# A change to a kernel

A Trainium2 kernel in raw Bass. Each change is traced through the code before it is run; then its result is given, and at the end why.

## The inputs

From the reference program:

~~~python
D_MODEL = 1024
BATCH = 1
SEQ = 512
DEPTH = 2
CHUNK = 64
HEAD_DIM = 64
A_HEADS = 8
A_LEFT_CHUNKS = 8
A_BAND = (A_LEFT_CHUNKS + 1) * CHUNK
REL_CLIP = 128
A_WIDTH = A_HEADS * HEAD_DIM
B_HEADS = 8
B_KV_HEADS = 2
B_WINDOW = 128
B_LEFT_CHUNKS = B_WINDOW // CHUNK - 1
B_BAND = (B_LEFT_CHUNKS + 1) * CHUNK
B_WIDTH = B_HEADS * HEAD_DIM
B_KV_WIDTH = B_KV_HEADS * HEAD_DIM
N_BRANCHES = 2
IN_COLS = 3 * A_WIDTH + B_WIDTH + 2 * B_KV_WIDTH + N_BRANCHES * D_MODEL
D_FF = 2816
N_EXPERTS = 8
TOP_K = 2
D_FF_EXPERT = 1408
N_DENSE = (DEPTH + 1) // 2
N_MOE = DEPTH // 2
EPS = 1e-6
NEG_INF = -1e30
kernel_name = "hybrid_chunk_relpos_swa_sink_moe"
_drawn_inputs = setup_inputs
def setup_inputs(seed: int = 0) -> dict:
    key = jax.random.key(seed)
    ks = jax.random.split(key, 20)
    def nrm(k, shape, scale):
        return jax.random.normal(k, shape, jnp.float32) * scale
    return {
        "x": nrm(ks[0], (BATCH, SEQ, D_MODEL), 1.0),
        "norm_mix": 1.0 + nrm(ks[1], (DEPTH, D_MODEL), 0.05),
        "w_in": nrm(ks[2], (DEPTH, D_MODEL, IN_COLS), D_MODEL ** -0.5),
        "b_gate": nrm(ks[3], (DEPTH, N_BRANCHES * D_MODEL), 0.1),
        "rel_bias": nrm(ks[4], (DEPTH, A_HEADS, 2 * REL_CLIP + 1), 0.1),
        "sinks": nrm(ks[5], (DEPTH, B_HEADS), 0.5),
        "w_branch_a": nrm(ks[6], (DEPTH, A_WIDTH, D_MODEL), A_WIDTH ** -0.5),
        "w_branch_b": nrm(ks[7], (DEPTH, B_WIDTH, D_MODEL), B_WIDTH ** -0.5),
        "w_out": nrm(ks[8], (DEPTH, D_MODEL, D_MODEL), D_MODEL ** -0.5),
        "norm_ffn": 1.0 + nrm(ks[9], (DEPTH, D_MODEL), 0.05),
        "ffn_w_gate": nrm(ks[10], (N_DENSE, D_MODEL, D_FF), D_MODEL ** -0.5),
        "ffn_w_up": nrm(ks[11], (N_DENSE, D_MODEL, D_FF), D_MODEL ** -0.5),
        "ffn_w_down": nrm(ks[12], (N_DENSE, D_FF, D_MODEL), D_FF ** -0.5),
        "w_router": nrm(ks[13], (N_MOE, D_MODEL, N_EXPERTS), D_MODEL ** -0.5),
        "moe_w_gate": nrm(ks[14], (N_MOE, N_EXPERTS, D_MODEL, D_FF_EXPERT), D_MODEL ** -0.5),
        "moe_w_up": nrm(ks[15], (N_MOE, N_EXPERTS, D_MODEL, D_FF_EXPERT), D_MODEL ** -0.5),
        "moe_w_down": nrm(ks[16], (N_MOE, N_EXPERTS, D_FF_EXPERT, D_MODEL), D_FF_EXPERT ** -0.5),
        "norm_final": 1.0 + nrm(ks[17], (D_MODEL,), 0.05),
    }
def setup_inputs(seed=0):
    import zlib
    import numpy as np
    out = dict(_drawn_inputs(seed))
    spreads = {}
    factors = {'b_gate': 3.989, 'rel_bias': 2.921, 'sinks': 3.804}
    for name, (base, spread) in spreads.items():
        noise = np.random.default_rng([zlib.crc32(name.encode()), seed]).standard_normal(out[name].shape)
        drawn = base * np.exp(spread * noise) if base else spread * noise
        out[name] = __import__('jax').numpy.asarray(drawn.astype(out[name].dtype))
    for name, factor in factors.items():
        out[name] = (out[name] * factor).astype(out[name].dtype)
    return out
~~~

## The kernel

This version passes the check below. Parts that the changes do not touch are left out, as marked.

~~~python
from contextlib import ExitStack
import concourse.bass as bass
from concourse import mybir
F32 = mybir.dt.float32
F32R = mybir.dt.float32r
BF16 = mybir.dt.bfloat16
U32 = mybir.dt.uint32
I32 = mybir.dt.int32
ALU = mybir.AluOpType
ACT = mybir.ActivationFunctionType
AX = mybir.AxisListType
P = 128
D = 1024
T = 512
DEPTH = 2
KD = D // P
TT = T // P
# ... lines 18 to 26 left out
UNIT = 8 * P
RAW = 4
SPL = 2
# ... lines 30 to 34 left out
N_MIX = U_OUT + N_OUT
# ... lines 36 to 42 left out
PT_BLOCKS = 10
U_ROUTER = MIX_START[1] + N_MIX
EXPERTS = 8
# ... lines 46 to 53 stand in the diff
ROUNDS = -(-T // CAP)
LISTS = ROUNDS * EXPERTS * SLOTS
PAD_H, PAD_Y = T, 2 * T
LOOP_SLOT = 16
def build_kernel(nc, xT, g_mix, w_in, b_gate, rel_ext, sinks, w_a, w_b, w_out, g_ffn, w_gu, w_down, w_router,
                 moe_gu, moe_down, g_ffn_row, g_final_row, out):
    ctx = ExitStack()
    with ctx:
        def sb(name, shape, dt=F32, where=ctx):
            return where.enter_context(nc.sbuf_tensor(name, shape, dt))
        def sem(name):
            return ctx.enter_context(nc.semaphore(name))
# ... lines 66 to 77 left out
        xs = sb("xs", [P, KD, T], F32, dense)
# ... lines 79 to 107 left out
        bg = sb("bg", [P, DEPTH, N_GATE], F32, attn)
# ... lines 109 to 113 left out
        silu = sb("silu", [P, 2, T], F32, ffn)
        act = sb("act", [P, 2, T], F32, ffn)
        ffn.close()
# ... lines 117 to 125 stand in the diff
        picks = sb("picks", [P, TT, EXPERTS], BF16, routed)
        before = sb("before", [P, P], BF16, routed)
        all_ones = sb("all_ones", [P, P], BF16, routed)
        spot = sb("spot", [P, 10, 2 * TT], F32, routed)
        entry = sb("entry", [P, 2 * TT, 2], F32, routed)
        zeros = sb("zeros", [1, D], F32, routed)
        numbers = sb("numbers", [P, P], F32, routed)
        in_column = sb("in_column", [P, 2 * TT, LISTS], F32, routed)
        row_hit = sb("row_hit", [P, 2 * TT, P], F32R, routed)
        entry_hit = sb("entry_hit", [P, 2 * TT, LISTS, 2], F32R, routed)
        lists = sb("lists", [P, LISTS, 2], U32, routed)
        last_row = sb("last_row", [P, SLOTS, TT], F32, routed)
        last_gate = sb("last_gate", [P, TT], F32, routed)
        tile_base = sb("tile_base", [P, TT], F32, routed)
        counts = sb("counts", [P, EXPERTS], I32, routed)
        most = sb("most", [P, 1], I32, routed)
# ... lines 142 to 148 stand in the diff
        xt_both = sb("xt_both", [P, KD, P], F32R, expert)
        m_silu = sb("m_silu", [P, SLOTS, T], F32, expert)
        m_act = sb("m_act", [P, SLOTS, T], F32, expert)
        at_hi = sb("at_hi", [P, KFE, P], F32R, expert)
        at_lo = sb("at_lo", [P, KFE, P], F32R, expert)
# ... lines 154 to 167 stand in the diff
        y_more = nc.dram_tensor("y_more", [2 * T, D], F32, kind="Internal").ap()
        ps = ctx.enter_context(nc.psum_tensor("ps", [P, 8, T], F32))
        S_BANK, T_BANK, O_BANK, SUM_BANK = 2, 4, 6, 7
# ... lines 171 to 195 left out
        m_full = [sem(f"m_full{i}") for i in range(M_RAW)]
        m_hi_ready, m_lo_ready, m_done = sem("m_hi_ready"), sem("m_lo_ready"), sem("m_done")
        rows_turned, rows_copied = sem("rows_turned"), sem("rows_copied")
# ... lines 199 to 205 left out
        zero_row_sent, h_row_sent = sem("zero_row_sent"), sem("h_row_sent")
# ... lines 207 to 213 left out
        stage_free = sem("stage_free")
        moe_done = sem("moe_done")
        rel_copied = [sem("rel_copied0"), sem("rel_copied1")]
# ... lines 217 to 223 stand in the diff
            for c, nb in enumerate(CHUNKS):
# ... lines 225 to 238 stand in the diff
                return gf_row[:, k * T:(k + 1) * T]
            n = MIX_START[DEPTH - 1] + U_OUT + 5 + (k - 2) // 2
            return raw[:, n % RAW, k % 2 * T:(k % 2 + 1) * T]
        H32_AT = ((0,), (1,), (), (), (2,), (3,), (4, 5, 6), (7,))
        def router_parts():
            of = w_hi[:, U_ROUTER % SPL, :].rearrange("p (k c) -> p k c", c=P)
            return of[:, :, 0:EXPERTS], of[:, :, EXPERTS:2 * EXPERTS]
        router_raw = raw[:, U_ROUTER % RAW, :].rearrange("p (k c) -> p k c", c=P)[:, :, 0:EXPERTS]
        FIRST_LOADS = ((0, 1), (2, 3), (4,), (5,), (6,))
        TURN_LATER = 2
        TURN_LAST, TURN_X = DOWN0 + 2, (DOWN0 + 4, DOWN0 + 7)
# ... lines 250 to 256 stand in the diff
        ZERO_PIECES = 8
        OUT_PIECES = ((0, 0, D), (1, 0, D), (2, 0, D), (3, 0, T), (3, T, D))
        MORE_SEC = (ROUNDS - 1) * EXPERTS
        TURN_BANKS = (0, 4)
        T_MOVES = 2 * len(CHUNKS) + 1
        def parts_of(hi, lo, both, sl, c0, c1):
            if sl == 0:
                return hi[:, c0:c1, :], lo[:, c0:c1, :]
            return both[:, c0:c1, 0:TAIL], both[:, c0:c1, TAIL:P]
# ... lines 266 to 287 left out
                return [(0, 2, 2, 2), (1, 4, 2, 2), (2, 6, 2, 2), (3, 9, 3, 1)]
            return [(2, 4, 2, 2), (1, 2, 2, 1), (3, 7, 3, 1)]
        def split_of(n, c0, c1):
# ... lines 291 to 297 stand in the diff
            return (0, 4, 6)[t % 3]
        def unit_bank(u):
            return UNIT_BANKS[u % 4] if u < N_PROJ else u % 2
# ... lines 301 to 319 left out
        def _(sp):
            def load(n, src):
                if n >= RAW:
                    sp.wait_ge(lo_ready, n - RAW + 1)
                sp.dma_start(raw[:, n % RAW, 0:src.shape[1]], src).then_inc(raw_full[n % RAW], 16)
            def expert_unit(e, u):
# ... lines 326 to 332 stand in the diff
            sp.dma_start(gains[:, 0:DEPTH, :], g_mix).then_inc(gains_in, 16)
            load_x(0)
# ... lines 335 to 341 left out
            sp.dma_start(bg[:], b_gate).then_inc(small_in, 16)
            for layer in range(DEPTH):
                sp.dma_start(sink[:, layer, :], bass.AP(tensor=sinks.tensor, offset=layer * HEADS, ap=[[0, P], [1, HEADS]])).then_inc(small_in, 16)
                sp.dma_start(far[:, layer, :], bass.AP(tensor=rel_ext.tensor, offset=layer * HEADS * 384,
                                                       ap=[[0, P], [384, HEADS]]), allow_slow_non_contiguous=True).then_inc(small_in, 16)
            for layer in range(DEPTH):
                n = MIX_START[layer]
                for u in range(0 if layer else RAW, U_BR):
# ... lines 350 to 354 left out
                    if n + u == RAW:
                        sp.dma_start(gains[:, DEPTH:2 * DEPTH, :], g_ffn).then_inc(gains_in, 16)
                for j, (which, i) in enumerate(BRANCHES):
                    load(n + U_BR + j, (w_a, w_b)[which][layer, i])
                for u in range(N_OUT):
                    load(n + U_OUT + u, w_out[layer, u])
                    if layer == DEPTH - 1 and u >= 3:
                        if u == 3:
                            sp.wait_ge(unit_done, n + U_OUT)
                        for v in FIRST_LOADS[u - 3]:
                            expert_unit(0, v)
                if layer == 0:
                    for u in range(N_GU):
                        load(FFN_START + u, w_gu[u])
                        if u % 2 and u // 2 < 2 * ZERO_PIECES:
                            q = u // 2
                            sp.dma_start((y_dram, y_more)[q % 2].rearrange("(q p) d -> q p d", p=P)[q // 2].rearrange("p (r c) -> p r c", c=2 * P),
                                         bias_t[:, 0:1, 0:2 * P].to_broadcast([P, D // (2 * P), 2 * P])).then_inc(zero_sent, 16)
# ... lines 373 to 376 left out
            def weights(first, sections):
                with sp.Fori(0, sections) as i:
                    own, following = i % EXPERTS, (i + 1) % EXPERTS
                    for u in range(M_UNITS):
                        sp.wait_ge(m_lo_ready, i * M_UNITS + (first * M_UNITS + u + 1))
                        expert_unit(own if u + M_RAW < M_UNITS else following, u + M_RAW)
            for t in range(TT):
                sp.wait_ge(rows_copied, t + 1)
# ... lines 385 to 402 stand in the diff
                    if j == 0:
                        sp.wait_ge(pool_out, 1)
                    else:
                        sp.wait_ge(dve_out, j)
                    sp.dma_start(out[t * P:(t + 1) * P, c0:c1], x_rows[:, t, c0:c1] if t else first_out).then_inc(out_sent, 16)
# ... lines 408 to 420 stand in the diff
            sp.wait_ge(out_sent, 16 * len(OUT_PIECES))
        @block.gpsimd
        def _(pool):
# ... lines 424 to 427 left out
            pool.memset(mean_of[:], 1.0 / D).then_inc(basics, 1)
# ... lines 429 to 450 left out
            def gate_lo(layer, g, half):
                n = MIX_START[layer] + U_GATE + g + 2
                c0, c1 = half * UNIT // 2, (half + 1) * UNIT // 2
# ... lines 454 to 601 left out
            for sl in range(SLOTS):
                pool.wait_ge(xg_in[sl], 16 * (N_SEC + 2))
            pool.wait_ge(rows_in, 16)
            def first_rows():
                pool.wait_ge(mixed, 1)
                pool.tensor_tensor(first_out, x_rows[:, 0, :], gf_row[:], ALU.mult).then_inc(scaled, 1)
                pool.wait_ge(scaled, 1)
                pool.wait_ge(inv_ready, 1)
                pool.tensor_scalar(first_out, first_out, r1[:, 6, 0:1], None, ALU.mult).then_inc(pool_out, 1)
            with pool.If(pool.value_load(most[0:1, 0:1], min_val=0, max_val=T) > CAP):
                moves(N_SEC, MORE_SEC, y_more)
                for sl in range(SLOTS):
                    pool.wait_ge(y_sent[sl], 16 * (N_SEC + MORE_SEC - 1))
                    pool.wait_ge(xg_in[sl], 16 * (N_SEC + MORE_SEC + 2))
# ... lines 616 to 620 left out
        def _(act_):
            A = act_
            def split_hi(n, cols=UNIT):
# ... lines 624 to 626 left out
                A.activation(split_of(n, 0, cols)[0], raw[:, n % RAW, 0:cols], ACT.Copy).then_inc(hi_ready, 1)
# ... lines 628 to 645 left out
            def rows_copy(q):
                t = q % TT
                A.wait_ge(rows_turned, q + 1)
                rows = ps[:, x_bank(q):x_bank(q) + 2, :].rearrange("p b c -> p (b c)")
                if q < TT:
                    A.activation(h_rows[:, t, :], rows, ACT.Copy, scale=rinv[:, 3, t:t + 1]).then_inc(rows_copied, 1)
                else:
                    A.activation(x_rows[:, t, :], rows, ACT.Copy).then_inc(rows_copied, 1)
# ... lines 654 to 660 stand in the diff
                    A.wait_ge(x_in[k], 16)
                    if k == 0:
                        A.wait_ge(gains_in, 16)
# ... lines 664 to 667 left out
                A.activation(h_hi[:, k, :], xs[:, k, :], ACT.Copy, scale=gains[:, gain_of(j), k:k + 1]).then_inc(h_hi_ready, 1)
            def spread_rms(j):
                A.wait_ge(rinv_spread, j + 1)
                A.activation(rms_inv[:], ps[:, SUM_BANK, :], ACT.Copy).then_inc(rms_ready, 1)
# ... lines 672 to 684 left out
            for layer in range(DEPTH):
# ... lines 686 to 705 left out
                def v_copy(u):
                    i = layer * N_V + u
                    A.wait_ge(vT_turned, i + 1)
                    A.activation(v_both[:, :, 2 * u:2 * (u + 1), 0:HD],
                                 ps[:, T_BANK + i % 2, :].rearrange("p (t h c) -> p t h c", h=2, c=HD),
                                 ACT.Copy).then_inc(v_hi_ready, 1)
# ... lines 712 to 724 left out
                for tick in range(STEPS + 6):
                    if 2 <= tick < STEPS + 2:
# ... lines 727 to 732 left out
                        A.activation(pT_hi[:, own_blocks(tick - 2), :],
                                     ps[:, T_BANK + s % 2, 0:st["nk"]].rearrange("p (b c) -> p b c", c=P),
                                     ACT.Copy).then_inc(pT_hi_ready, 1)
# ... lines 736 to 755 left out
                    if tick >= 8 and tick % 4 == 0:
# ... lines 757 to 761 left out
                        A.activation(y_other[r:r + HD, :], ps[HD - r:P - r, O_BANK + hh % 2, :], ACT.Copy).then_inc(y_moved, 1)
# ... lines 763 to 766 left out
                A.activation(y_tiles(2 * HEADS - 1)[0][r:r + HD, :], y_sum[r:r + HD, :], ACT.Copy).then_inc(y_hi_ready, 1)
                for j, (which, i) in enumerate(BRANCHES):
                    A.wait_ge(unit_done, n + j + 1)
                    split_hi(n + j + 2)
                    for mm in range(2 if which else 0):
                        m = layer * KD + 2 * i + mm
                        A.wait_ge(merged32, m + 1)
                        A.activation(merged[:, 2 * (2 * i + mm), :], term(mm, 0), ACT.Copy, scale=0.5).then_inc(merged_hi, 1)
                last = n0 + N_MIX
                warm_root()
                for u in range(N_OUT):
                    n = n0 + U_OUT + u
                    A.wait_ge(unit_done, n + 1)
                    if layer == DEPTH - 1 and n + 2 == last:
                        A.wait_ge(raw_full[last % RAW], 16 * (last // RAW + 1))
                        A.wait_ge(unit_done, last - SPL + 1)
                        A.activation(router_parts()[0], router_raw, ACT.Copy).then_inc(hi_ready, 1)
                    elif layer == 0 or n + 2 < last:
# ... lines 785 to 791 stand in the diff
                            if k >= 2 and k % 2 == 0:
                                A.wait_ge(lo_ready, n0 + U_OUT + 5 + (k - 2) // 2 + 1)
                            A.activation(h32(k), xs[:, k, :], ACT.Copy, scale=gains[:, gain_of(norm_i + 1), k:k + 1]).then_inc(h32_ready, 1)
                if layer == 0:
# ... lines 796 to 798 left out
                    for u in range(N_GU):
# ... lines 800 to 807 left out
                        else:
                            A.wait_ge(act_ready, f + 1)
                            A.activation(a_hi[:, f, :], act[:, f % 2, :], ACT.Copy).then_inc(a_hi_ready, 1)
# ... lines 811 to 824 left out
            A.activation(logits_T, ps[0:2 * EXPERTS, LOGIT_BANK, :], ACT.Copy).then_inc(logits_ready, 1)
# ... lines 826 to 828 left out
                rows_copy(q)
            A.wait_ge(gap_ready, 1)
# ... lines 831 to 836 stand in the diff
                    A.activation(parts_of(xt_hi, xt_lo, xt_both, sl, 4 * hb, 4 * hb + 4)[0],
                                 used_columns(ps[:, TURN_BANKS[sl] + hb, :].rearrange("p (k c) -> p k c", c=P), sl), ACT.Copy).then_inc(xt_hi_ready, 1)
            turned_x(0, 0)
            turned_x(0, 1)
            def section(i, first, slots, last=False):
                def moved(half, of):
                    A.activation(m_other[:, half, 0:of.shape[1]], of, ACT.Copy).then_inc(tail_moved, 1)
                def last_high(sl):
                    for half in range(2):
                        A.activation(last_parts[sl][0][:, half * T:(half + 1) * T], ps[:, Y_BANKS[sl] + half, :],
# ... lines 847 to 853 stand in the diff
                    v = u + M_SPL
                    if not last or v < M_UNITS:
                        expert_hi(i * (16 * (M_UNITS // M_RAW)) + 16 * (first * (M_UNITS // M_RAW) + v // M_RAW + 1), v)
                    for c in range(len(CHUNKS)):
                        w = CHUNKS[c] * P
                        if u == CHUNK_END[c]["gate"]:
                            if slots > 1:
# ... lines 861 to 864 left out
                            A.activation(m_silu[:, 0, 0:w], ps[:, 0, 0:w], ACT.Silu).then_inc(m_silu_ready, SLOTS // slots)
                            if slots > 1:
                                A.wait_ge(tail_summed, i * len(CHUNKS) + (len(CHUNKS) * first + c + 1))
# ... lines 868 to 871 left out
                    if u in TURNED_AT:
                        c = TURNED_AT[u]
                        nb = CHUNKS[c]
                        for sl in range(slots):
                            A.wait_ge(at_turned, i * 6 + (6 * first + SLOTS + 2 * c + sl + 1))
                            A.activation(parts_of(at_hi, at_lo, at_both, sl, 4 * c, 4 * c + nb)[0],
                                         used_columns(ps[:, 4 + sl, 0:nb * P].rearrange("p (k c) -> p k c", c=P), sl),
                                         ACT.Copy).then_inc(at_hi_ready, SLOTS // slots)
                    if u in TURN_X:
                        turned_x(i * 4 + 4 * (first + 1), TURN_X.index(u))
                if last:
                    last_high(slots - 1)
                    A.sem_inc(tail_moved, 1 if slots > 1 else T_MOVES)
                    return
                A.wait_ge(stage_free, i * SLOTS + (SLOTS * first + 1))
                A.activation(y_stage[:, 0, :], ps[:, Y_BANKS[0]:Y_BANKS[0] + 2, :].rearrange("p b c -> p (b c)"),
                             ACT.Copy).then_inc(y_copied, SLOTS // slots)
                if slots > 1:
                    A.activation(m_other[:].rearrange("p b c -> p (b c)"),
                                 ps[TAIL:P, Y_BANKS[1]:Y_BANKS[1] + 2, :].rearrange("p b c -> p (b c)"),
                                 ACT.Copy).then_inc(tail_moved, 1)
                else:
                    A.sem_inc(tail_moved, T_MOVES)
            def norm_rows():
                warm_root()
                A.wait_ge(stage_free, SLOTS * N_SEC)
                for t in range(TT):
                    A.wait_ge(mixed, t + 1)
                    A.activation(y_stage[:, t % 2, :], x_rows[:, t, :], ACT.Square, accum_out=r1[:, 8, t:t + 1]).then_inc(sq_ready, 1)
                    A.wait_ge(sq_ready, t + 1)
                    A.activation(r1[:, 9, t:t + 1], r1[:, 8, t:t + 1], ACT.Sqrt, scale=1.0 / D, bias=eps[:, 0:1]).then_inc(root_ready, 1)
# ... lines 903 to 919 left out
            with A.Else():
# ... lines 921 to 923 left out
                with A.Else():
                    section(0, LAST, SLOTS, last=True)
                    norm_rows()
        @block.vector
        def _(V):
            def split_lo(n, cols=UNIT):
                V.wait_ge(hi_ready, n + 1)
                hi, lo = split_of(n, 0, cols)
                V.tensor_tensor(lo, raw[:, n % RAW, 0:cols], hi.bitcast(F32), ALU.subtract).then_inc(lo_ready, 1)
# ... lines 933 to 940 stand in the diff
                V.wait_ge(squared, i + 1)
                if k == 0:
# ... lines 943 to 948 left out
            def h_split_lo(i):
                j, k = i // KD, i % KD
                V.wait_ge(h_hi_ready, i + 1)
                V.scalar_tensor_tensor(out=h_lo[:, k, :], in0=xs[:, k, :], scalar=gains[:, gain_of(j), k:k + 1],
                                       in1=h_hi[:, k, :].bitcast(F32), op0=ALU.mult, op1=ALU.subtract).then_inc(h_lo_ready, 1)
# ... lines 954 to 981 left out
            for layer in range(DEPTH):
# ... lines 983 to 1096 left out
                def merge_lo(i, mm):
                    m = layer * KD + 2 * i + mm
                    V.wait_ge(merged_hi, m + 1)
                    V.scalar_tensor_tensor(out=merged[:, 2 * (2 * i + mm) + 1, :], in0=term(mm, 0), scalar=0.5,
                                           in1=merged[:, 2 * (2 * i + mm), :].bitcast(F32), op0=ALU.mult,
                                           op1=ALU.subtract).then_inc(merged_lo, 1)
# ... lines 1103 to 1117 left out
                last = n0 + N_MIX
                for u in range(N_OUT):
                    n = n0 + U_OUT + u
                    if layer == DEPTH - 1 and n + 2 == last:
                        V.wait_ge(hi_ready, last + 1)
                        V.tensor_tensor(router_parts()[1], router_raw, router_parts()[0].bitcast(F32), ALU.subtract).then_inc(lo_ready, 1)
                    elif layer == 0 or n + 2 < last:
                        split_lo(n + 2)
                    V.wait_ge(unit_done, n + 1)
# ... lines 1127 to 1133 stand in the diff
                    split_lo(FFN_START + 2)
                    V.wait_ge(rms_ready, norm_i + 2)
                    for u in range(N_GU):
# ... lines 1137 to 1192 left out
            V.tensor_tensor(r1[:, 2, :], r1[:, 1, :], r1[:, 0, :], ALU.subtract).then_inc(gap_ready, 1)
            rank, col, row, past1, past2, past3, past4, tails, rounds, col0 = (spot[:, j, :] for j in range(10))
# ... lines 1195 to 1217 left out
            V.wait_ge(rows_turned, TT)
            for c in range(2):
                mine = slice(c * TT, (c + 1) * TT)
                entries(c, 0, SOON)
                V.tensor_tensor(row_hit[:, mine, :], numbers[:].unsqueeze(1).to_broadcast([P, TT, P]),
                                row[:, mine].unsqueeze(2).to_broadcast([P, TT, P]), ALU.is_equal).then_inc(places_ready, 1)
# ... lines 1224 to 1235 left out
            link(V.tensor_scalar(r1[:, 2, :], r1[:, 3, :], 1.0, None, ALU.add))
            link(V.reciprocal(r1[:, 4, :], r1[:, 2, :]))
            link(V.tensor_tensor(r1[:, 5, :], r1[:, 4, :], r1[:, 3, :], ALU.mult))
            V.wait_ge(lists_summed, 2)
            later = ps[:, 3, 0:2 * (LISTS - SOON)].rearrange("p (c i) -> p c i", i=2)
# ... lines 1241 to 1246 stand in the diff
            V.tensor_tensor(last_row[TAIL:P, 1, :], tile_base[0:TAIL, :], tail_row, ALU.add)
            V.tensor_tensor(r1[:, 10, :], first_[:, :, LAST], r1[:, 4, :], ALU.mult)
            link(V.tensor_tensor(r1[:, 11, :], second[:, :, LAST], r1[:, 5, :], ALU.mult))
            V.tensor_tensor(last_gate[:], r1[:, 10, :], r1[:, 11, :], ALU.add)
# ... lines 1251 to 1256 left out
                    V.wait_ge(xt_hi_ready, done + (2 * sl + hb + 1))
                    hi, lo = parts_of(xt_hi, xt_lo, xt_both, sl, 4 * hb, 4 * hb + 4)
                    lo_of(lo, used_columns(ps[:, TURN_BANKS[sl] + hb, :].rearrange("p (k c) -> p k c", c=P), sl), hi).then_inc(xt_lo_ready, 1)
# ... lines 1260 to 1270 stand in the diff
                for u in range(M_UNITS):
                    for c in range(len(CHUNKS)):
                        w = CHUNKS[c] * P
                        if u == CHUNK_END[c]["gate"] and slots > 1:
# ... lines 1275 to 1277 left out
                        if u == CHUNK_END[c]["up"]:
                            V.wait_ge(m_done, i * M_UNITS + (first * M_UNITS + u + 1))
                            V.wait_ge(m_silu_ready, i * 6 + (6 * first + SLOTS + 2 * c + 1))
                            V.wait_ge(at_turned, i * 6 + (6 * first + 2 * c + 1))
                            V.tensor_tensor(m_act[:, 0, 0:w], m_silu[:, 0, 0:w], ps[:, 2, 0:w],
                                            ALU.mult).then_inc(m_act_ready, SLOTS // slots)
                            if slots > 1:
# ... lines 1285 to 1288 left out
                                V.wait_ge(tail_up, i * len(CHUNKS) + (len(CHUNKS) * first + c + 1))
# ... lines 1290 to 1297 left out
                    if u in TURNED_AT:
                        c = TURNED_AT[u]
                        nb = CHUNKS[c]
                        for sl in range(slots):
                            V.wait_ge(at_hi_ready, i * 6 + (6 * first + 2 * c + sl + 1))
                            hi, lo = parts_of(at_hi, at_lo, at_both, sl, 4 * c, 4 * c + nb)
                            lo_of(lo, used_columns(ps[:, 4 + sl, 0:nb * P].rearrange("p (k c) -> p k c", c=P), sl),
                                  hi).then_inc(at_lo_ready, SLOTS // slots)
                    if u in TURN_X:
                        turned_x(i * 4 + 4 * (first + 1), TURN_X.index(u))
                if last:
                    for sl in range(slots):
                        for half in range(2):
                            V.wait_ge(last_hi, 2 * sl + half + 1)
                            hi, lo = (part[:, half * T:(half + 1) * T] for part in last_parts[sl])
                            lo_of(lo, ps[:, Y_BANKS[sl] + half, :], hi).then_inc(last_lo, 1 if slots > 1 else SLOTS)
                    if slots == 1:
                        V.sem_inc(tail_summed, len(CHUNKS))
                        V.sem_inc(tail_up, len(CHUNKS))
# ... lines 1317 to 1332 left out
            def finish(j):
                t, c0, c1 = OUT_PIECES[j]
# ... lines 1335 to 1390 left out
        def _(E):
            def unit_ready(n):
                E.wait_ge(lo_ready, n + 1)
            def tile_products(n, i, bank, hi, lo, first, final):
                wh, wl = split_of(n, i * P, (i + 1) * P)
# ... lines 1396 to 1469 left out
            for layer in range(DEPTH):
# ... lines 1471 to 1519 left out
                for tick in range(STEPS + 4):
# ... lines 1521 to 1558 left out
                    if 4 <= tick:
                        pair, half = (tick - 4) // 2, tick % 2
# ... lines 1561 to 1563 left out
                        products = pair_products(pair)
# ... lines 1565 to 1613 left out
                if layer == 0:
# ... lines 1615 to 1622 left out
                    for u in range(N_DOWN):
                        n = FFN_START + N_GU + u
                        m, part = u // 3, u % 3
# ... lines 1626 to 1685 left out
            turn_rows(1, 16)
            E.wait_ge(tail_clear, 1)
            def passes(first, sections, always_both):
# ... lines 1689 to 1695 stand in the diff
                            E.matmul(out, hi[:, x, :], wh, start=start, stop=False)
                            E.matmul(out, hi[:, x, :], wl, start=False, stop=False)
                            return E.matmul(out, lo[:, x, :], wh, start=False, stop=stop)
                        def turn_act(c):
                            for sl in range(SLOTS):
                                E.wait_ge(m_act_ready, i * 6 + (6 * first + SLOTS + 2 * c + sl + 1))
                                E.wait_ge(at_lo_ready, i * 6 + (6 * first + 2 * c + sl + 1))
                                if sl < slots:
# ... lines 1704 to 1710 left out
                        for u, (what, c, j, cols) in enumerate(UNITS):
# ... lines 1712 to 1714 left out
                            E.wait_ge(m_lo_ready, i * M_UNITS + (first * M_UNITS + u + 1))
                            if what != "down":
                                if j == 0 and c:
                                    E.wait_ge(m_silu_ready if what == "gate" else m_act_ready, i * 6 + (6 * first + SLOTS + 2 * c))
                                if j == 0 and not c and what == "up":
                                    E.wait_ge(y_copied, i * SLOTS + (SLOTS * first + SLOTS))
                                for sl in range(slots):
                                    if u == 0 and sl:
                                        E.wait_ge(xt_lo_ready, i * 4 + (4 * first + 4))
                                    for k in (2 * j, 2 * j + 1):
                                        mm = products(ps[:, (0 if what == "gate" else 2) + sl, 0:w], xt_hi, xt_lo, xt_both, sl, k,
                                                      u, (k % 2) * w, w, k == 0, k == KD - 1)
                                mm.then_inc(m_done, 1)
# ... lines 1728 to 1751 stand in the diff
                                if u in TURN_X:
                                    if u == TURN_X[0]:
                                        E.wait_ge(m_silu_ready, i * 6 + (6 * first + SLOTS + 2 * len(CHUNKS)))
                                    else:
                                        E.wait_ge(at_lo_ready, i * 6 + (6 * first + SLOTS + 2 * len(CHUNKS)))
# ... lines 1757 to 1765 left out
            def place_last(slots):
                E.wait_ge(last_rows_ready, 1)
                E.wait_ge(xt_lo_ready, 4 * (N_SEC + 1))
                if slots == 1:
                    keep_warm(6, PLACE_BANKS[1])
                for t, sl in PLACE_ORDER[slots - 1]:
                    for half in range(2):
                        if t == 0:
                            E.wait_ge(last_lo, 2 * sl + half + 1 if slots > 1 else SLOTS * (half + 1))
# ... lines 1775 to 1786 left out
def host_layout(i):
# ... lines 1788 to 1790 left out
    A, Bw = 512, 512
    w_in = np.asarray(i["w_in"])
    o = np.cumsum([0, 512, 512, 512, 512, 128, 128, 2048])
    cols = lambda a, n: np.arange(a, a + n)
# ... lines 1795 to 1840 left out
~~~

## The check

Each version is built for the chip and then run in the instruction-level simulator with its race detector on. The run must end, and the outputs must be finite and agree with the reference within bounds. A version can fail by a data race, a semaphore race, a deadlock, NaN or inf, wrong values, a read of memory that it has not written, or a refusal by the build. The simulator fills memory that was never written with NaN and refuses most reads of bytes that still belong to an earlier tile.

## Change 1, to the kernel above

~~~diff
--- before.py
+++ after.py
@@ -46,8 +46,10 @@
 D_FFE = 1408
 KFE = D_FFE // P
 CHUNKS = (4, 4, 3)
-M_RAW, M_SPL = 7, 5
-M_UNITS = 8 * len(CHUNKS) + KFE
+N_DOWN_E = KFE + 1
+M_RAW, M_SPL = 12, 6
+M_UNITS = 8 * len(CHUNKS) + N_DOWN_E
+M_EARLY = 7
 SLOTS = 2
 TAIL = P // 2
 CAP = P + TAIL
@@ -117,9 +119,9 @@
         routed = ExitStack()
         x_rows = sb("x_rows", [P, TT, D], F32, routed)
         h_rows = sb("h_rows", [P, TT, D], F32, routed)
-        m_raw = sb("m_raw", [P, M_RAW, UNIT], F32, routed)
-        m_hi = sb("m_hi", [P, M_SPL, UNIT], F32R, routed)
-        m_lo = sb("m_lo", [P, M_SPL, UNIT], F32R, routed)
+        m_raw = sb("m_raw", [P, M_EARLY, UNIT], F32, routed)
+        m_hi = sb("m_hi", [P, M_SPL - 1, UNIT], F32R, routed)
+        m_lo = sb("m_lo", [P, M_SPL - 1, UNIT], F32R, routed)
         gf_row = sb("gf_row", [P, D], F32, routed)
         rt = sb("rt", [P, 14, TT, EXPERTS], F32, routed)
         r1 = sb("r1", [P, 12, TT], F32, routed)
@@ -142,7 +144,10 @@
         routed.close()
         dense.close()
         expert = ExitStack()
-        y_in = sb("y_in", [P, 2, 2, D], F32, expert)
+        m_raw_last = sb("m_raw_last", [P, UNIT], F32, expert)
+        m_hi_last = sb("m_hi_last", [P, UNIT], F32R, expert)
+        m_lo_last = sb("m_lo_last", [P, UNIT], F32R, expert)
+        y_last_lo = sb("y_last_lo", [P, D], F32R, expert)
         xg = sb("xg", [P, SLOTS, D], F32, expert)
         xt_hi = sb("xt_hi", [P, KD, P], F32R, expert)
         xt_lo = sb("xt_lo", [P, KD, P], F32R, expert)
@@ -154,14 +159,20 @@
         at_both = sb("at_both", [P, KFE, P], F32R, expert)
         m_other = sb("m_other", [TAIL, 2, T], F32, expert)
         y_stage = sb("y_stage", [P, SLOTS, D], F32, expert)
-        y_last_lo = sb("y_last_lo", [P, D], F32R, expert)
         expert.close()
         logits_T = y_stage[0:2 * EXPERTS, 0, 0:T]
         flat = lambda tile: tile[:].rearrange("p f c -> p (f c)")[:, 0:D]
         last_parts = ((flat(at_hi), flat(at_lo)), (flat(at_both), y_last_lo[:]))
         last_hit = row_hit[:].rearrange("p (s t) c -> p s t c", s=SLOTS)
-        def y_of(t):
-            return y_in[:, t, :, :] if t < 2 else h_rows[:, 2 * (t - 2):2 * (t - 1), :]
+        def raw_of(u):
+            b = u % M_RAW
+            return m_raw[:, b, :] if b < M_EARLY else h_rows[:, b - M_EARLY, :] if b < M_EARLY + TT else m_raw_last[:]
+        def hi_of(u):
+            return m_hi[:, u % M_SPL, :] if u % M_SPL < M_SPL - 1 else m_hi_last[:]
+        def lo_part(u):
+            return m_lo[:, u % M_SPL, :] if u % M_SPL < M_SPL - 1 else m_lo_last[:]
+        def y_of(t, c):
+            return raw_of(2 * M_RAW + 2 * t + c)
         h_dram = nc.dram_tensor("h_dram", [T + 1, D], F32, kind="Internal").ap()
         rel_rows = nc.dram_tensor("rel_rows", [DEPTH, HEADS, P, REL], F32, kind="Internal").ap()
         y_dram = nc.dram_tensor("y_dram", [2 * T, D], F32, kind="Internal").ap()
@@ -217,7 +228,7 @@
         zero_sent, mix_open, premixed = sem("zero_sent"), sem("mix_open"), sem("premixed")
         y0_done = sem("y0_done")
         last_rows_ready, last_hi, last_lo, placed, kept = (sem(n) for n in ("last_rows_ready", "last_hi", "last_lo", "placed", "kept"))
-        y_back = [sem(f"y_back{t}") for t in range(TT)]
+        y_back = [sem(f"y_back{m}") for m in range(2 * TT)]
         mixed, mix_step, sq_ready, root_ready, inv_ready, scaled, pool_out, dve_out = sem("mixed"), sem("mix_step"), sem("sq_ready"), sem("root_ready"), sem("inv_ready"), sem("scaled"), sem("pool_out"), sem("dve_out")
         N_SMALL = 5
         def expert_units():
@@ -225,14 +236,26 @@
                 for what in ("gate", "up"):
                     for j in range(4):
                         yield what, c, j, 2 * nb * P
-            for f in range(KFE):
+            for f in range(KFE - 1):
                 yield "down", 0, f, D
+            for half in range(2):
+                yield "down", half * T, KFE - 1, T
         UNITS = list(expert_units())
-        assert len(UNITS) == M_UNITS and M_UNITS % M_RAW == 0 and M_UNITS % M_SPL == 0
+        assert len(UNITS) == M_UNITS and M_UNITS % M_RAW == 0 and M_UNITS % M_SPL == 0 and M_UNITS == 3 * M_RAW
         CHUNK_END = {c: {w: max(u for u, x in enumerate(UNITS) if x[0] == w and x[1] == c) for w in ("gate", "up")}
                      for c in range(len(CHUNKS))}
         Y_BANKS = (6, 2)
-        DOWN0 = M_UNITS - KFE
+        DOWN0 = M_UNITS - N_DOWN_E
+        def down_turns(j, slots):
+            if j < KFE - 1:
+                turns = [(0, j, (0, 1)), (1, j - 1, (0, 1))]
+            elif j == KFE - 1:
+                turns = [(0, KFE - 1, (0,))]
+            else:
+                turns = [(0, KFE - 1, (1,)), (1, KFE - 2, (0, 1)), (1, KFE - 1, (0, 1))]
+            return [(sl, f, part) for sl, f, part in turns if sl < slots and f >= 0]
+        def down_unit(f, half):
+            return (DOWN0 + f, half * T) if f < KFE - 1 else (DOWN0 + f + half, 0)
         SOON = SLOTS * EXPERTS
         def h32(k):
             if k < 2:
@@ -250,7 +273,6 @@
         TURNED_AT = {CHUNK_END[0]["up"] + 1 + TURN_LATER: 0, CHUNK_END[1]["up"] + 1 + TURN_LATER: 1, TURN_LAST: 2}
         N_SEC = EXPERTS
         LAST = N_SEC - 1
-        MIX_LOADS = {16 + 2 * t: t for t in range(TT)}
         PREMIX = {25: (0,), 27: (1,), 29: (2,), 30: (3, 4), 31: (5,), 32: (6, 7)}
         PLACE_BANKS = (0, 4, 2, 6)
         PLACE_ORDER = ([(t, 0) for t in range(TT)], ((0, 0), (1, 0), (0, 1), (1, 1), (2, 0), (2, 1), (3, 0), (3, 1)))
@@ -291,7 +313,7 @@
             return w_hi[:, n % SPL, c0:c1], w_lo[:, n % SPL, c0:c1]
         def gain_of(j):
             return j // 2 + DEPTH * (j % 2)
-        first_out = y_in[:, 0, 0, :]
+        first_out = y_of(0, 0)
         def placed_rows(t):
             return ps[:, PLACE_BANKS[t]:PLACE_BANKS[t] + 2, :].rearrange("p b c -> p (b c)")
         def x_bank(t):
@@ -326,7 +348,8 @@
                 what, c, j, cols = UNITS[u % M_UNITS]
                 src = moe_down if what == "down" else moe_gu[c]
                 row = j if what == "down" else 4 * (what == "up") + j
-                sp.dma_start(m_raw[:, u % M_RAW, 0:cols], src[bass.ds(e, 1), row, :, :].rearrange("e p c -> p (e c)")
+                c0 = c if what == "down" else 0
+                sp.dma_start(raw_of(u)[:, 0:cols], src[bass.ds(e, 1), row, :, c0:c0 + cols].rearrange("e p c -> p (e c)")
                              ).then_inc(m_full[u % M_RAW], 16)
             def load_x(k):
                 sp.dma_start(xs[:, k, :], xT[:, k, :]).then_inc(x_in[k], 16)
@@ -385,18 +408,21 @@
                 sp.dma_start(h_dram[t * P:(t + 1) * P, :], h_rows[:, t, :]).then_inc(h_row_sent, 16)
             for sl in range(SLOTS):
                 sp.wait_ge(xg_in[sl], 16)
+            for u in range(M_EARLY, M_RAW):
+                if u == M_EARLY + TT:
+                    sp.wait_ge(rows_turned, 2 * TT)
+                expert_unit(0, u)
             weights(0, LAST)
-            def load_rows(t, of):
-                sp.dma_start(y_of(t), of[2 * t * P:2 * (t + 1) * P, :].rearrange("(p c) d -> p c d", c=2)
-                             ).then_inc(y_back[t], 16)
+            def load_rows(t, c, of):
+                sp.dma_start(y_of(t, c), of[2 * t * P:2 * (t + 1) * P, :].rearrange("(p c) d -> p c d", c=2)[:, c, :]
+                             ).then_inc(y_back[2 * t + c], 16)
             for u in range(M_UNITS - M_RAW):
                 sp.wait_ge(m_lo_ready, LAST * M_UNITS + u + 1)
                 expert_unit(LAST, u + M_RAW)
-                if u in MIX_LOADS:
-                    if MIX_LOADS[u] == 0:
-                        sp.wait_ge(mix_open, 1)
-                        sp.wait_ge(h_row_sent, 16 * TT)
-                    load_rows(MIX_LOADS[u], y_dram)
+            sp.wait_ge(mix_open, 1)
+            for m in range(2 * TT):
+                sp.wait_ge(m_lo_ready, LAST * M_UNITS + 2 * M_RAW + m + 1)
+                load_rows(m // 2, m % 2, y_dram)
             sp.dma_start(gf_row[:], bass.AP(tensor=g_final_row.tensor, offset=0, ap=[[0, P], [1, D]])).then_inc(rows_in, 16)
             def send_out():
                 for j, (t, c0, c1) in enumerate(OUT_PIECES):
@@ -408,13 +434,16 @@
             sp.wait_ge(counts_ready, 1)
             with sp.If(sp.value_load(most[0:1, 0:1], min_val=0, max_val=T) > CAP):
                 sp.wait_ge(m_lo_ready, N_SEC * M_UNITS)
+                sp.wait_ge(premixed, 2 * TT)
                 for u in range(M_RAW):
                     expert_unit(0, u)
                 weights(N_SEC, MORE_SEC)
                 sp.wait_ge(moe_done, 1)
-                sp.wait_ge(premixed, 2 * TT)
-                for t in range(TT):
-                    load_rows(t, y_more)
+                sp.wait_ge(m_lo_ready, (N_SEC + MORE_SEC) * M_UNITS + M_SPL)
+                for b in range(M_SPL, M_RAW):
+                    sp.wait_ge(m_full[b], 16 * (M_UNITS // M_RAW * (N_SEC + MORE_SEC) + 1))
+                for m in range(2 * TT):
+                    load_rows(m // 2, m % 2, y_more)
                 send_out()
             with sp.Else():
                 send_out()
@@ -654,7 +683,7 @@
             def expert_hi(full, u):
                 A.wait_ge(m_full[u % M_RAW], full)
                 cols = UNITS[u % M_UNITS][3]
-                A.activation(m_hi[:, u % M_SPL, 0:cols], m_raw[:, u % M_RAW, 0:cols], ACT.Copy).then_inc(m_hi_ready, 1)
+                A.activation(hi_of(u)[:, 0:cols], raw_of(u)[:, 0:cols], ACT.Copy).then_inc(m_hi_ready, 1)
             def h_split_hi(i):
                 j, k = i // KD, i % KD
                 if j == 0:
@@ -785,7 +814,7 @@
                         split_hi(n + 2)
                     square((norm_i + 1) * KD + u, u)
                     h_split_hi((norm_i + 1) * KD + u)
-                    if layer == DEPTH - 1 and 2 <= u < 2 + M_SPL:
+                    if layer == DEPTH - 1 and 2 <= u < 1 + M_SPL:
                         expert_hi(16, u - 2)
                     if layer == DEPTH - 1:
                         for k in H32_AT[u]:
@@ -831,6 +860,7 @@
             A.activation(r1[:, 3, :], r1[:, 2, :], ACT.Exp).then_inc(gap_exp, 1)
             for q in range(TT, 2 * TT):
                 rows_copy(q)
+            expert_hi(16, M_SPL - 1)
             def turned_x(done, sl):
                 for hb in range(2):
                     A.wait_ge(xt_turned, done + (2 * sl + hb + 1))
@@ -847,7 +877,7 @@
                                      ACT.Copy).then_inc(last_hi, 1)
                 A.activation(warm[:], eps[:], ACT.Silu)
                 for u in range(M_UNITS):
-                    if last and slots > 1 and u == M_UNITS - 2:
+                    if last and slots > 1 and u == M_UNITS - 3:
                         A.wait_ge(y0_done, N_SEC)
                         last_high(0)
                     A.wait_ge(m_done, i * M_UNITS + (first * M_UNITS + u + 1))
@@ -933,8 +963,8 @@
             def expert_lo(done, u):
                 cols = UNITS[u % M_UNITS][3]
                 V.wait_ge(m_hi_ready, done + (u + 1))
-                V.tensor_tensor(m_lo[:, u % M_SPL, 0:cols], m_raw[:, u % M_RAW, 0:cols],
-                                m_hi[:, u % M_SPL, 0:cols].bitcast(F32), ALU.subtract).then_inc(m_lo_ready, 1)
+                V.tensor_tensor(lo_part(u)[:, 0:cols], raw_of(u)[:, 0:cols], hi_of(u)[:, 0:cols].bitcast(F32),
+                                ALU.subtract).then_inc(m_lo_ready, 1)
             def lo_of(out, full, hi):
                 return V.tensor_tensor(out, full, hi.bitcast(F32), ALU.subtract)
             def sum_squares(i, k):
@@ -1127,7 +1157,7 @@
                     V.tensor_tensor(xs[:, u, :], xs[:, u, :], ps[:, T_BANK + n % 2, :], ALU.add).then_inc(x_updated, 1)
                     sum_squares((norm_i + 1) * KD + u, u)
                     h_split_lo((norm_i + 1) * KD + u)
-                    if layer == DEPTH - 1 and 2 <= u < 2 + M_SPL:
+                    if layer == DEPTH - 1 and 2 <= u < 1 + M_SPL:
                         expert_lo(0, u - 2)
                 rms(norm_i + 1)
                 if layer == 0:
@@ -1241,6 +1271,7 @@
             V.tensor_scalar(lists[:, SOON:LISTS, 0], later[:, :, 0], float(PAD_H), None, ALU.add)
             link(V.tensor_scalar(lists[:, SOON:LISTS, 1], later[:, :, 1], float(PAD_Y), None, ALU.add))
             V.sem_inc(lists_ready, 1)
+            expert_lo(0, M_SPL - 1)
             V.tensor_tensor(last_row[:, 0, :], tile_base[:], sums[:, SLOTS * LAST, 0:1].to_broadcast([P, TT]), ALU.add)
             tail_row = sums[0:TAIL, SLOTS * LAST + 1, 0:1].to_broadcast([TAIL, TT])
             V.tensor_tensor(last_row[0:TAIL, 1, :], tile_base[0:TAIL, :], tail_row, ALU.add)
@@ -1260,11 +1291,10 @@
             turned_x(0, 0)
             turned_x(0, 1)
             def mix(t, c, base):
-                if c == 0:
-                    V.wait_ge(y_back[t], 16 * (base + 1))
-                else:
+                V.wait_ge(y_back[2 * t + c], 16 * (base + 1))
+                if c:
                     V.wait_ge(premixed, 2 * TT * base + 2 * t + 1)
-                V.scalar_tensor_tensor(out=x_rows[:, t, :], in0=y_of(t)[:, c, :], scalar=r1[:, 4 + c, t:t + 1],
+                V.scalar_tensor_tensor(out=x_rows[:, t, :], in0=y_of(t, c), scalar=r1[:, 4 + c, t:t + 1],
                                        in1=x_rows[:, t, :], op0=ALU.mult, op1=ALU.add).then_inc(premixed, 1)
             def section(i, first, slots, last=False):
                 moves0 = T_MOVES * first
@@ -1689,7 +1719,7 @@
                 with E.Fori(0, sections) as i:
                     def pass_of(slots):
                         def products(out, hi, lo, both, sl, x, u, lo_col, n, start, stop):
-                            wh, wl = m_hi[:, u % M_SPL, lo_col:lo_col + n], m_lo[:, u % M_SPL, lo_col:lo_col + n]
+                            wh, wl = hi_of(u)[:, lo_col:lo_col + n], lo_part(u)[:, lo_col:lo_col + n]
                             if sl:
                                 E.matmul(out, both[:, x, :], wh, start=start, stop=False)
                                 return E.matmul(out, both[:, x, :], wl, start=False, stop=stop)
@@ -1728,24 +1758,20 @@
                                 if c and what == "gate" and j == TURN_LATER:
                                     turn_act(c - 1)
                             else:
-                                turns = [(0, j)] if slots == 1 else [(0, j), (1, j - 1)]
-                                if slots > 1 and j == KFE - 1:
-                                    turns.append((1, j))
-                                for sl, f in turns:
-                                    if f < 0:
-                                        continue
+                                for sl, f, part in down_turns(u - DOWN0, slots):
                                     if f == 0 and sl:
                                         E.wait_ge(m_act_ready, i * 6 + (6 * first + SLOTS + 2 * len(CHUNKS)))
                                     if f % 4 == 0:
                                         E.wait_ge(at_lo_ready, i * 6 + (6 * first + SLOTS + 2 * (f // 4) + sl + 1))
-                                    for half in range(2):
-                                        mm = products(ps[:, Y_BANKS[sl] + half, :], at_hi, at_lo, at_both, sl, f, DOWN0 + f,
-                                                      half * T, T, f == 0, f == KFE - 1)
-                                    if sl == slots - 1:
-                                        mm.then_inc(m_done, 1)
-                                    elif f == KFE - 1:
+                                    for half in part:
+                                        n, col = down_unit(f, half)
+                                        mm = products(ps[:, Y_BANKS[sl] + half, :], at_hi, at_lo, at_both, sl, f, n,
+                                                      col, T, f == 0, f == KFE - 1)
+                                        if sl == slots - 1 and (half or f == KFE - 1):
+                                            mm.then_inc(m_done, 1)
+                                    if sl < slots - 1 and f == KFE - 1 and half:
                                         mm.then_inc(y0_done, 1)
-                                if slots == 1 and j == KFE - 1:
+                                if slots == 1 and u == M_UNITS - 1:
                                     E.sem_inc(y0_done, 1)
                                 if u == TURN_LAST:
                                     turn_act(2)
~~~

### Trace

**Step 1. Inventory.**
- Constants: `N_DOWN_E` = 12, `M_RAW` 7→12, `M_SPL` 5→6, `M_UNITS` 35→36, `M_EARLY` = 7.
- Routed stack: `m_raw` keeps 7 slots, `m_hi` and `m_lo` keep 5.
- Expert stack: `y_in` goes; `m_raw_last`, `m_hi_last`, `m_lo_last` arrive; `y_last_lo` moves to the front.
- Accessors `raw_of`, `hi_of`, `lo_part`, `y_of(t, c)`; raw slots 7 to 10 are `h_rows`.
- `y_back` has 8 semaphores, `m_full` 12.
- `UNITS`: the last down row becomes two half units; `down_turns` and `down_unit` are new.
- `MIX_LOADS` goes; `first_out` moves to raw slot 0; the expert DMA gains a column slice.
- SP: loads of units 7 to 11, row loads one by one, fallback waits reordered.
- ACT and DVE: five units split early, unit 5 split later; `last_high(0)` at `M_UNITS - 3`.
- PE: operands through the accessors, down loop rewritten.

**Step 2. Counts and layout.** 24 + 10 + 2 = 36 = 3·12 = 6·6, so the assert holds. `y_in` took 2·2·1024·4 = 16384 bytes per partition. The four front tiles take 4·4096 = 16384, so `xg` through `y_stage` keep their offsets, including `logits_T`. The stack ends 4096 bytes earlier. The semaphores grow by 5 + 4 = 9; the total is not printed.

**Step 3. Do the new front tiles hit live data?** If `xs` heads the dense stack (lines 66 to 77 are left out), `m_raw_last` covers k 0 and 1, `m_hi_last` 2 and 3, `m_lo_last` 4 and 5, `y_last_lo` 6 and 7. The last users of `xs` are the PE row turns. SP issues unit 11 after `sp.wait_ge(rows_turned, 2 * TT)`. ACT writes `m_hi_last` after `rows_copy(7)`, which waits `rows_turned` ≥ 8. DVE writes `m_lo_last` after `m_hi_ready` ≥ 6, incremented by that ACT write. PE matmuls complete in program order, so count 8 covers every earlier turn.

**Step 4. Can unit 5 block?** Unit 5 is in `FIRST_LOADS`, so `m_full[5]` reaches 16 without later work. ACT reaches it after rows 4 to 7 are copied. DVE waits for it after `lists_ready`; `gap_ready` and both list sums precede. PE runs `turn_rows(1, 16)` before `tail_clear`. No printed edge from those turns leads back to DVE work after `expert_lo(0, 5)`. The turn body is left out. Early loops cover units 0 to 4, slots 0 to 4 of the five-slot tiles; unit 5 uses the separate tiles.

**Step 5. Is `h_rows` free when units 7 to 10 land?** The removed `h_row_sent` wait guarded the reads of `h_rows` by `sp.dma_start(h_dram[...], h_rows[:, t, :])`. What remains is `sp.wait_ge(xg_in[sl], 16)`. The first 16 should be the first gather from `h_dram`, and the total `16 * (N_SEC + 2)` fits two prefetched gathers plus one per section. That gather must follow the completion of all four row stores. The pool lines are left out, so its wait is not visible; the gather depends on the same data, so the order is transitive if it is guarded. No other printed reader of `h_rows` follows.

**Step 6. Raw ring.** First loop trip, u = 0: SP waits `m_lo_ready` ≥ 1 and loads unit 12 into slot 0. u = 23: unit 35 into slot 11. u = 24: unit 36 of the next expert, `UNITS[0]`, slot 0. u = 35: unit 47, slot 11. ACT at u = 0 takes v = 6 with threshold 16; v = 12 wants 32; v = 41 wants 64. After seven sections and 24 last loads every `m_full` has 1 + 21 + 2 = 24 increments of 16, equal to 3·8. Each slot has one load in flight, since `m_lo_ready` for the older unit requires its landing.

**Step 7. Column slice.** Unit 34 reads `moe_down` row 10, columns 0:512; unit 35 reads columns 512:1024. Each lands at columns 0:512 of its slot. Gate and up use c0 = 0, the full former width. The e dimension has size one as before, and the last dimension remains contiguous.

**Step 8. PE down loop, two slots.** j = 0: slot 0, f = 0, no increment. j = 1: slot 1, f = 0, increment at half 1. j = 9 gives nine in total. j = 10: slot 0, f = 10, half 0 only, none. j = 11: slot 0 half 1, then `y0_done`; slot 1 f = 9 gives the tenth; f = 10 gives two more. Total 12. With one slot: ten full units, then one for each half, also 12, and `y0_done` at u = 35. Each output bank gets f = 0 first with `start`, and f = 10 with `stop`.

**Step 9. Split slots against PE.** At u = 35 PE still reads units 33, 34, 35 in slots 3, 4, 5. ACT may write unit 39 to slot 3 only after `m_done` ≥ 34, which f = 9 of slot 1 gives. Unit 40 needs 35, given at slot 1 half 0, after slot 0 has read half 0. Could PE starve at u = 35? It needs `m_lo_ready` 36; unit 35 is split at ACT's u = 29 after `m_done` 30, which PE gives at its u = 30. No cycle.

**Step 10. `last_high(0)` at u = 33.** It waits `y0_done`, raised during PE's u = 35, whose inputs were split by u = 29. It reads banks 6 and 7 while PE writes 2 and 3. It overwrites `at_hi`; slot 1 reads only `at_both`. `at_both` is overwritten only after `m_done` 36.

**Step 11. Row loads.** m = 0 waits for unit 24's lo and fills slot 0; m = 7 waits for unit 31 and fills slot 7, `h_rows[:, 0]`. Lo ready implies both readers finished. DVE mixes m = 0 at u = 25 and m = 7 at u = 32; unit 31's lo belongs to about u = 25. `mix_open` still gates `y_dram` reads. `mix` waits on its own `y_back[2t + c]`. GpSimd writes `first_out` after `mixed` ≥ 1, hence after row 0 was consumed.

**Step 12. Fallback.** `premixed` 8 now precedes reloads of the slots. At the end the increments are 24 + 1 + 48 = 73, matching `M_UNITS // M_RAW * 24 + 1`. Slots 0 to 5 are covered by the `m_lo_ready` wait, 6 to 11 by `m_full`.

**Step 13. Does any user misread the new c value 512?** Printed PE uses of c sit under `what != "down"`. Lines 1712 to 1714, where `w` seems to be set, are left out; an index `CHUNKS[c]` there would fail for unit 35, but that cannot be read here.

**Step 14. Weighing.** No printed line gives a fault. The riskiest new access is the weight DMA into `h_rows` in place of the `h_row_sent` wait, closed by `sp.wait_ge(xg_in[sl], 16)` through the gather. The front tiles over `xs` are closed by `rows_turned` ≥ 8. The forecast is a pass, with residual risk in the unseen pool wait and the unseen definition of `w`.

Verdict before the run: it passes the check (chance of passing: 77 in 100).

### Result

The version passed the check. It also gave the right result on a Trainium2 chip.

## Why change 1 passed

A near version failed with a data race:

~~~text
RaceCondition: Single-core race (core 0)
WRITE(m_raw_last) without proper synchronization with prior op READ(xs) which is PE instruction #5032, but this WRITE is only synchronized with PE instructions through #5031. The current op is SDMA packets on HWDGE queue of SP (qSPDynamicHW) engines 0,1,2,3,4,5,6,7,8,9,10,11,12,13,14,15 (#217 on engine 0).
Prior Instruction I-15937 :  PE Matmult wait:S[rows_copied]>=4 out=[dt.float32@ps_set:[[4096, 128], [1, 128]]] in=[dt.float32@ident_set:[[128, 128], [1, 128]], dt.float32@xs_set+256:[[4096, 128], [1, 128]]] start_tensor_calc=True stop_tensor_calc=True is_transpose=True tile_size=(128, 128) tile_position=(0, 0) 
[cut]
~~~

From that version to this one:

~~~diff
--- before.py
+++ after.py
@@ -410,4 +410,6 @@
                 sp.wait_ge(xg_in[sl], 16)
             for u in range(M_EARLY, M_RAW):
+                if u == M_EARLY + TT:
+                    sp.wait_ge(rows_turned, 2 * TT)
                 expert_unit(0, u)
             weights(0, LAST)
~~~

The easiest place to break is the weight load of unit 11. `raw_of(11)` is `m_raw_last[:]`, a front tile of the expert stack, which reuses the bytes of `xs`. PE still reads `xs` there for its row turns.

The near version lacked only `sp.wait_ge(rows_turned, 2 * TT)`. Its message pairs WRITE(m_raw_last), a DMA on SP's queue, with PE instruction #5032. That transpose waits `rows_copied>=4` and reads `xs_set+256`, which is k = 0, columns 256 to 383, so token tile 2. The write was ordered only through #5031. The other printed waits of SP, `rows_copied` up to 4 and `xg_in[sl]` 16, did not cover that read.

In this version, at `u == M_EARLY + TT` (11), SP waits for `rows_turned` 8. `rows_copy(q)` waits `q + 1`, so 8 stands for the last turn, q = 7. The Trainium skill's TensorE page says matmuls complete in program order, so this count covers #5032 too. Units 7 to 10 go to `h_rows` and do not need this wait.

The deciding rule comes from the message: a write into reused bytes must be ordered after each earlier read. ACT's split into `m_hi_last` follows `rows_copy(7)`, and DVE's into `m_lo_last` follows `m_hi_ready` 6.

The trace in hindsight. The forecast was right. Step 3 decided it: it placed `m_raw_last` over `xs` k 0 and 1 and closed the load with `rows_turned` 8, the very line the near version lacked. Its layout was conditional; the message's `xs_set+256` confirms the overlap. 

Step 4 left out the turn body, step 5 assumed the hidden pool wait before the gathers from `h_dram`, and step 13 left open how `w` is set for the down halves. The pass shows no failure from any of them on the tested path, though it does not print those lines. Whether the fallback of step 12 was taken is not shown.

To carry over. When a weight ring gains a slot in a tile that reuses an older tile's bytes, find the last read of the old tile on every engine and check that the first DMA into the slot is issued behind a wait whose count covers that read, directly or through another engine's wait, not only an earlier copy.
